# A change to a kernel

A Trainium2 kernel in raw Bass. Each change is traced through the code before it is run; then its result is given, and at the end why.

## The inputs

From the reference program:

~~~python
D_MODEL = 1024
BATCH = 1
SEQ = 512
DEPTH = 1
DEC_BATCH = 8
DEC_SEQ = 8
PAST_LEN = 4096
PAGE_SIZE = 128
D_MIX = D_MODEL
D_CONV = D_MIX // 2
D_POOL = D_MIX - D_CONV
CONV_HEADS = 8
CONV_WIDTH = 31
POOL_WINDOWS = (2, 4, 8, 16)
POOL_GROUPS = len(POOL_WINDOWS)
POOL_GROUP_DIM = D_POOL // POOL_GROUPS
POOL_MAX = max(POOL_WINDOWS)
D_FF = 2816
N_MOD = 9
HALF = 0.5
EPS = 1e-6
kernel_name = "hybrid_conformer_conv_multiscale_pool_decoder_step"
_drawn_inputs = setup_inputs
def setup_inputs(seed: int = 0) -> dict:
    key = jax.random.key(seed)
    ks = jax.random.split(key, 26)
    def nrm(k, shape, scale=1.0):
        return jax.random.normal(k, shape, jnp.float32) * scale
    def gain(k, shape):
        return 1.0 + nrm(k, shape, 0.05)
    return {
        "x_prompt": nrm(ks[0], (BATCH, SEQ, D_MODEL)),
        "x_sample": nrm(ks[1], (DEC_BATCH, DEC_SEQ, D_MODEL)),
        "state_conv": nrm(ks[2], (DEPTH, DEC_BATCH, CONV_WIDTH - 1, D_CONV), 0.5),
        "state_pool": nrm(ks[3], (DEPTH, DEC_BATCH, POOL_MAX - 1, D_POOL)),
        "c_prompt": nrm(ks[4], (BATCH, D_MODEL)),
        "c_sample": nrm(ks[5], (DEC_BATCH, D_MODEL)),
        "w_ada": nrm(ks[6], (DEPTH, D_MODEL, N_MOD * D_MODEL), 0.02),
        "b_ada": nrm(ks[7], (DEPTH, N_MOD * D_MODEL), 0.01),
        "g_ffn1": gain(ks[8], (DEPTH, D_MODEL)),
        "w_ffn1_up": nrm(ks[9], (DEPTH, D_MODEL, 2 * D_FF), D_MODEL ** -0.5),
        "w_ffn1_down": nrm(ks[10], (DEPTH, D_FF, D_MODEL), D_FF ** -0.5),
        "g_mix": gain(ks[11], (DEPTH, D_MODEL)),
        "w_in": nrm(ks[12], (DEPTH, D_MODEL, 2 * D_CONV + D_POOL), D_MODEL ** -0.5),
        "w_dw": nrm(ks[13], (DEPTH, CONV_WIDTH, D_CONV), CONV_WIDTH ** -0.5),
        "b_dw": nrm(ks[14], (DEPTH, D_CONV), 0.01),
        "ln_g": gain(ks[15], (DEPTH, D_CONV)),
        "ln_b": nrm(ks[16], (DEPTH, D_CONV), 0.01),
        "w_pool": nrm(ks[17], (DEPTH, POOL_GROUPS, POOL_GROUP_DIM, POOL_GROUP_DIM), POOL_GROUP_DIM ** -0.5),
        "pool_scale": gain(ks[18], (DEPTH, D_POOL)),
        "w_out": nrm(ks[19], (DEPTH, D_MIX, D_MODEL), D_MIX ** -0.5),
        "g_ffn2": gain(ks[20], (DEPTH, D_MODEL)),
        "w_ffn2_up": nrm(ks[21], (DEPTH, D_MODEL, 2 * D_FF), D_MODEL ** -0.5),
        "w_ffn2_down": nrm(ks[22], (DEPTH, D_FF, D_MODEL), D_FF ** -0.5),
        "g_final": gain(ks[23], (D_MODEL,)),
    }
def setup_inputs(seed=0):
    import zlib
    import numpy as np
    out = dict(_drawn_inputs(seed))
    spreads = {}
    factors = {'b_ada': 3.86,
     'g_ffn1': 5.841,
     'b_dw': 8.0,
     'ln_g': 27.686,
     'ln_b': 200.0,
     'pool_scale': 21.685,
     'g_ffn2': 6.014}
    for name, (base, spread) in spreads.items():
        noise = np.random.default_rng([zlib.crc32(name.encode()), seed]).standard_normal(out[name].shape)
        drawn = base * np.exp(spread * noise) if base else spread * noise
        out[name] = __import__('jax').numpy.asarray(drawn.astype(out[name].dtype))
    for name, factor in factors.items():
        out[name] = (out[name] * factor).astype(out[name].dtype)
    return out
~~~

## The kernel

This version passes the check below. Parts that the changes do not touch are left out, as marked.

~~~python
from contextlib import ExitStack
import concourse.bass as bass
from concourse import mybir
F32 = mybir.dt.float32
F32R = mybir.dt.float32r
ALU = mybir.AluOpType
ACT = mybir.ActivationFunctionType
P = 128
D_MODEL = 1024
SEQ = 512
DEC_BATCH = 8
DEC_SEQ = 8
# ... lines 13 to 16 left out
POOL_MAX = max(WINDOWS)
D_FF = 2816
N_MOD = 9
EPS = 1e-6
KD = D_MODEL // P
CONV_CHUNKS = D_CONV // P
GROUPS = len(WINDOWS)
ROWS = 1 + DEC_BATCH
TOKENS = SEQ + DEC_SEQ * DEC_BATCH
# ... lines 26 to 31 stand in the diff
FFN1 = 0
GLU = FFN1 + FFN_UNITS
POOL_IN = GLU + CONV_CHUNKS
OUT = POOL_IN + GROUPS // 2
FFN2 = OUT + KD // 2
UNITS = FFN2 + FFN_UNITS
CONV_PAD = WIDTH - 1
POOL_PAD = POOL_MAX - 1
# ... lines 40 to 46 left out
ADA_QUARTERS = 4
ADA_N = D_MODEL // 4
SHIFT = (0, 3, 6)
SCALE = (1, 4, 7)
GATE = (2, 5, 8)
V_ADA, V_G, V_GF = 0, 72, 96
V_LNG, V_LNB, V_BDW, V_PSC = 104, 108, 112, 116
# ... lines 54 to 56 left out
def trunk(nc, x_in, w_units, w_ada, w_pool, vectors, conv_state, pool_state,
          y_out, conv_p_out, pool_p_out, conv_s_out, pool_s_out):
    ctx = ExitStack()
    with ctx:
        def sb(name, shape, dt=F32):
            return ctx.enter_context(nc.sbuf_tensor(name, shape, dt))
        def sem(name):
            return ctx.enter_context(nc.semaphore(name))
        with nc.sbuf_tensor("h_hi", [P, 8, TOKENS], F32R) as h_hi, \
                nc.sbuf_tensor("h_lo", [P, 8, TOKENS], F32R) as h_lo:
# ... lines 67 to 76 left out
        ctx.enter_context(nc.sbuf_tensor("h_room", [P, 2 * 8 * TOKENS], F32))
        x = sb("x", [P, KD, TOKENS])
        hm_hi = sb("hm_hi", [P, KD, TOKENS], F32R)
        hm_lo = sb("hm_lo", [P, KD, TOKENS], F32R)
        w_raw = sb("w_raw", [P, 2, UNIT])
        w_hi = sb("w_hi", [P, 2, UNIT], F32R)
        w_lo = sb("w_lo", [P, 2, UNIT], F32R)
        ada_raw = sb("ada_raw", [P, ADA_SLOTS, 2, D_MODEL])
        vec = sb("vec", [P, V_ALL])
# ... lines 86 to 92 stand in the diff
        sil = sb("sil", [P, TOKENS])
        full = sb("full", [P, 2, TOKENS])
        sq = sb("sq", [P, 2, TOKENS])
        acc = sb("acc", [P, TOKENS])
        rstd = sb("rstd", [P, TOKENS])
        gated = sb("gated", [P, 2, HALF_STEPS * DEC_BATCH * 2])
        conv_s = sb("conv_s", [P, CONV_CHUNKS, CONV_S])
        pool_s = sb("pool_s", [P, GROUPS, POOL_S])
        wp_raw = sb("wp_raw", [P, GROUPS * P])
# ... lines 102 to 112 stand in the diff
        state_out, y_sent = sem("state_out"), sem("y_sent")
        zeroed, ident_zero, ident_ready, consts_ready, cond_ready = (
            sem("zeroed"), sem("ident_zero"), sem("ident_ready"), sem("consts_ready"), sem("cond_ready"))
        ada_used, ada_copied, ada_turned = sem("ada_used"), sem("ada_copied"), sem("ada_turned")
        mod_step, mod_ready = sem("mod_step"), sem("mod_ready")
        w_hi_ready, w_lo_ready = sem("w_hi_ready"), sem("w_lo_ready")
        tile_done = (sem("tile_a_done"), sem("tile_b_done"))
        tile_read = (sem("tile_a_read"), sem("tile_b_read"))
        h_hi_ready, h_lo_ready = sem("h_hi_ready"), sem("h_lo_ready")
# ... lines 122 to 129 stand in the diff
        wp_hi_ready, wp_lo_ready = sem("wp_hi_ready"), sem("wp_lo_ready")
        pooled_hi_ready, pooled_lo_ready = sem("pooled_hi_ready"), sem("pooled_lo_ready")
        pmix_done, pmix_hi_ready, pmix_lo_ready = sem("pmix_done"), sem("pmix_hi_ready"), sem("pmix_lo_ready")
        ln_sum_done, ln_centred, ln_sq_ready, ln_var_mm = (
            sem("ln_sum_done"), sem("ln_centred"), sem("ln_sq_ready"), sem("ln_var_mm"))
        ln_std_ready, ln_rstd_ready, ln_scaled = sem("ln_std_ready"), sem("ln_rstd_ready"), sem("ln_scaled")
        vmix_full, vmix_hi_ready, vmix_lo_ready = sem("vmix_full"), sem("vmix_hi_ready"), sem("vmix_lo_ready")
        def halves(ps):
            return ps[:, :, 0:HALF]
        def by_half(t):
            return t.rearrange("p (h n) -> p h n", h=2)
        def prompt(t):
            return t[:, :, 0:HALF_PROMPT]
        def sample(t):
            return t[:, :, HALF_PROMPT:HALF]
        def steps(t):
            return t.rearrange("p h (t b) -> p h t b", b=DEC_BATCH)
        def over_steps(rows):
            return rows.unsqueeze(1).unsqueeze(1).broadcast_to([P, 2, HALF_STEPS, DEC_BATCH])
        def split2(t):
            return t.rearrange("p (h n) -> p h n", h=2)
        def col(a, n=1):
            return vec[:, a:a + n]
        def ffn_parts(first_unit, ffn):
            u, out = first_unit, []
            for part, n in enumerate(FF_PARTS):
                before = ffn * sum(FF_PARTS) + sum(FF_PARTS[:part])
                tiles_before = ffn * (len(FF_PARTS) + 1) * KD + part * KD
                out.append((part, n, u, u + n, before, tiles_before))
                u += n + KD // 2
            return out
        FFNS = (ffn_parts(FFN1, 0), ffn_parts(FFN2, 1))
# ... lines 162 to 175 stand in the diff
            sp.dma_start(vec[:], vectors).then_inc(vec_in, 16)
            for c in range(0, KD, 2):
                sp.dma_start(x[:, c:c + 2, :], x_in[:, c:c + 2, :]).then_inc(x_in_sem, 16)
            for a in range(2 * ADA_QUARTERS):
# ... lines 180 to 182 left out
            for u in range(2):
                sp.dma_start(w_raw[:, u, :], w_units[u]).then_inc(w_raw_ready[u], 16)
            sp.dma_start(conv_s[:, :, 0:CONV_PAD * DEC_BATCH], conv_state).then_inc(state_in, 16)
            sp.dma_start(pool_s[:, :, 0:POOL_PAD * DEC_BATCH], pool_state).then_inc(state_in, 16)
            sp.dma_start(wp_raw[:], w_pool).then_inc(wp_in, 16)
            with sp.Fori(1, UNITS // 2) as i:
                for side in range(2):
                    sp.wait_ge(w_lo_ready, i * 2 + (side - 1))
                    sp.dma_start(w_raw[:, side, :], w_units[i * 2 + side]).then_inc(w_raw_ready[side], 16)
            for c in range(KD):
                sp.wait_ge(y_ready, c + 1)
                sp.dma_start(y_out[:, c, :], x[:, c, :]).then_inc(y_sent, 16)
            sp.wait_ge(y_sent, 16 * KD)
# ... lines 196 to 206 stand in the diff
                        k = 2 * q + kk
                        for g in range(4):
                            mm = pe.matmul(ada_ps[32 * g:32 * g + 32, s % 2, 0:ADA_N], cond[:, k, :],
                                           ada_raw[:, a % ADA_SLOTS, kk, ADA_N * g:ADA_N * (g + 1)],
                                           start=(k == 0), stop=(k == KD - 1))
                    mm.then_inc(ada_used, 1)
            def ada_turn(s):
                pe.wait_ge(ada_copied, s + 1)
                pe.wait_ge(ident_ready, 1)
                if s >= 2:
                    pe.wait_ge(mod_ready, s - 1)
                for j in range(2):
                    mm = pe.transpose(ada_ps[:, s % 2, ADA_N + P * j:ADA_N + P * (j + 1)],
                                      ada_rows[:, P * j:P * (j + 1)], ident[:])
                mm.then_inc(ada_turned, 1)
            def passes(ps, w_slot, block_col, hi, lo, k, first, last):
                cols = slice(block_col * P, (block_col + 1) * P)
                for n, (w, r) in enumerate(((w_hi, hi), (w_hi, lo), (w_lo, hi))):
                    for h in range(2):
# ... lines 226 to 237 stand in the diff
                pe.wait_ge(w_lo_ready, u + 1)
                for t in range(2):
                    if not first:
                        pe.wait_ge(tile_read[t], u)
                for k in range(KD):
                    pe.wait_ge(*arrive(k))
                    for t in range(2):
                        mm = passes(tiles[t], side, 2 * k + t, hi, lo, k, k == 0, k == KD - 1)
                        if k == KD - 1:
# ... lines 247 to 285 stand in the diff
            ada_products(6)
            ada_products(7)
            ada_turn(6)
            ada_turn(7)
            pe.wait_ge(wp_lo_ready, 1)
            for g in range(GROUPS):
# ... lines 292 to 294 left out
                for n, (w, r) in enumerate(((wp_hi, pooled_hi), (wp_hi, pooled_lo), (wp_lo, pooled_hi))):
                    for h in range(2):
                        mm = pe.matmul(stat_ps[:, h, 0:HALF], w[:, g * P:(g + 1) * P],
# ... lines 298 to 300 left out
            for c in range(CONV_CHUNKS):
                pe.wait_ge(conv_tap, 2 * WIDTH * (c + 1))
                for h in range(2):
                    mm = pe.matmul(stat_ps[:, h, 0:HALF], ones[:], v[:, c, HALF * h:HALF * (h + 1)],
                                   start=(c == 0), stop=(c == CONV_CHUNKS - 1))
            mm.then_inc(ln_sum_done, 1)
            pe.wait_ge(mod_ready, 8)
            for c in range(CONV_CHUNKS):
                pe.wait_ge(ln_sq_ready, c + 1)
                for h in range(2):
                    mm = pe.matmul(ada_ps[:, h, 0:HALF], ones[:], sq[:, c % 2, HALF * h:HALF * (h + 1)],
                                   start=(c == 0), stop=(c == CONV_CHUNKS - 1))
                mm.then_inc(ln_var_mm, 1)
            unit_by_chunk(OUT, 0, hm_hi, hm_lo, lambda k: (pmix_lo_ready, k + 1) if k < GROUPS
# ... lines 315 to 325 stand in the diff
                act.wait_ge(ada_used, a - ADA_SLOTS + 1)
                act.dma_start(ada_raw[:, a % ADA_SLOTS], w_ada[a]).then_inc(ada_raw_ready[a % ADA_SLOTS], 16)
            def ada_load_first(s):
                for q in range(ADA_SLOTS):
                    ada_load(ADA_QUARTERS * s + q)
            def ada_copy(s):
                act.wait_ge(ada_used, ADA_QUARTERS * (s + 1))
# ... lines 333 to 335 left out
            def split_hi(u, side, first=False):
                act.wait_ge(w_raw_ready[side], 16 * (u // 2 + 1) if isinstance(u, int) else (u - side) * 8 + 16)
                if not first:
# ... lines 339 to 359 stand in the diff
                nc.scalar.activation(by_half(sil[:]), halves(tile_a), ACT.Silu).then_inc(tile_read[0], 1)
                act.wait_ge(tile_read[1], u + 1)
                nc.scalar.activation(h_hi[:, local, :], full[:, side, :], ACT.Copy).then_inc(h_hi_ready, 1)
# ... lines 363 to 390 stand in the diff
                                 ACT.Silu).then_inc(cond_ready, 1)
            for c in range(KD):
                square(0, c)
            root(0)
            ada_copy(0)
# ... lines 396 to 411 stand in the diff
            act.wait_ge(wp_in, 16)
            act.wait_ge(tile_done[1], GLU)
            nc.scalar.activation(wp_hi[:], wp_raw[:], ACT.Copy).then_inc(wp_hi_ready, 1)
            for c in range(CONV_CHUNKS):
                u = GLU + c
                act.wait_ge(tile_done[0], u + 1)
                if c:
                    act.wait_ge(tile_read[1], u)
                nc.scalar.activation(by_half(sil[:]), halves(tile_a), ACT.Sigmoid).then_inc(tile_read[0], 1)
# ... lines 421 to 437 left out
            def pool_scale(g):
# ... lines 439 to 445 left out
                nc.scalar.activation(sample(m), split2(s[:, POOL_P + POOL_PAD * DEC_BATCH:]), ACT.Copy,
                                     scale=1.0 / w).then_inc(scaled_ready, 1)
# ... lines 448 to 484 left out
            nc.scalar.activation(by_half(acc[:]), halves(ada_ps), ACT.Sqrt, scale=1.0 / D_CONV,
                                 bias=eps).then_inc(ln_std_ready, 1)
            def vmix_buffer(c):
                return (full, sq)[c // 2][:, c % 2, :]
            def vmix_round(c):
                act.wait_ge(vmix_full, c + 1)
                nc.scalar.activation(hm_hi[:, GROUPS + c, :], vmix_buffer(c), ACT.Copy).then_inc(vmix_hi_ready, 1)
            for c in range(CONV_CHUNKS):
                act.wait_ge(ln_scaled, c + 1)
                nc.scalar.activation(vmix_buffer(c), v[:, c, :], ACT.Silu, scale=col(V_LNG + c),
                                     bias=col(V_LNB + c)).then_inc(vmix_full, 1)
# ... lines 496 to 511 stand in the diff
            mod_steps = [0]
            def mod_evacuate(s):
                dve.wait_ge(ada_turned, s + 1)
                dve.wait_ge(vec_in, 16)
                for j in range(2):
                    rows = ada_ps[:, s % 2, ADA_N + P * j:ADA_N + P * (j + 1)].rearrange("p (g r) -> p g r", g=4)[:, :, 0:ROWS]
                    bias = col(V_ADA + KD * s, KD).rearrange("p (g j) -> p g j", j=2)[:, :, j:j + 1]
                    ins = nc.vector.tensor_tensor(
                        mod[:, s].rearrange("p (g j) r -> p g j r", j=2)[:, :, j, :], rows,
                        bias.broadcast_to([P, 4, ROWS]), ALU.add)
                if s not in SCALE and s not in (GATE[0], GATE[2]):
                    ins.then_inc(mod_ready, 1)
                    dve.wait_ge(mod_ready, s + 1)
                    return
                ins.then_inc(mod_step, 1)
                mod_steps[0] += 1
                dve.wait_ge(mod_step, mod_steps[0])
                if s in SCALE:
                    n = SCALE.index(s)
                    g = col(V_G + KD * n, KD).unsqueeze(2).broadcast_to([P, KD, ROWS])
                    nc.vector.scalar_tensor_tensor(gain[:, n], mod[:, s], 1.0, g, ALU.add, ALU.mult).then_inc(mod_ready, 1)
                else:
# ... lines 534 to 574 stand in the diff
                nc.vector.tensor_tensor(by_half(full[:, side, :]), by_half(sil[:]), halves(tile_b),
                                        ALU.mult).then_inc(tile_read[1], 1)
                dve.wait_ge(h_hi_ready, before + local + 1)
                nc.vector.tensor_tensor(h_lo[:, local, :], full[:, side, :], h_hi[:, local, :].bitcast(F32),
                                        ALU.subtract).then_inc(h_lo_ready, 1)
            def residual(u, m, t, e, s):
                ps = tiles[t]
                xm = by_half(x[:, m, :]) if isinstance(m, int) else by_half(x[:, bass.ds(m, 1), :].rearrange("p o n -> p (o n)"))
# ... lines 583 to 593 left out
            def down_unit(u, i, e0, s):
                for t in range(2):
                    residual(u, i * 2 + t, t, e0 + i * 2 + t, s)
            def down_and_squares(first_unit, e0, s, n):
                for i in range(KD // 2):
                    u = first_unit + i
                    residual(u, 2 * i, 0, e0 + 2 * i, s)
                    if i:
                        add_square(n, 2 * i - 1)
                    residual(u, 2 * i + 1, 1, e0 + 2 * i + 1, s)
# ... lines 604 to 632 stand in the diff
                if c == 0:
                    dve.wait_ge(pads_ready, 1)
                    dve.wait_ge(state_in, 32)
                dve.wait_ge(tile_read[0], u + 1)
                dve.wait_ge(tile_done[1], u + 1)
                s = by_half(sil[:])
                nc.vector.tensor_tensor(split2(conv_p[:, c, CONV_PAD:]), prompt(s), prompt(tile_b),
                                        ALU.mult)
                nc.vector.tensor_tensor(split2(conv_s[:, c, CONV_PAD * DEC_BATCH:]), sample(s), sample(tile_b),
                                        ALU.mult).then_inc(tile_read[1], 1)
# ... lines 643 to 686 left out
            for c in range(CONV_CHUNKS):
                vc = by_half(v[:, c, :])
                nc.vector.scalar_tensor_tensor(vc, halves(stat_ps), -1.0 / D_CONV, vc, ALU.mult,
                                               ALU.add).then_inc(ln_centred, 1)
            dve.wait_ge(ln_std_ready, 1)
            dve.wait_ge(pmix_lo_ready, GROUPS)
            nc.vector.reciprocal(rstd[:], acc[:]).then_inc(ln_rstd_ready, 1)
            dve.wait_ge(ln_rstd_ready, 1)
            for c in range(CONV_CHUNKS):
                nc.vector.tensor_tensor(v[:, c, :], v[:, c, :], rstd[:], ALU.mult).then_inc(ln_scaled, 1)
            for c in range(CONV_CHUNKS):
                dve.wait_ge(vmix_hi_ready, c + 1)
                nc.vector.tensor_tensor(hm_lo[:, GROUPS + c, :], (full, sq)[c // 2][:, c % 2, :],
# ... lines 700 to 710 stand in the diff
            def split_lo(u, side):
# ... lines 712 to 722 stand in the diff
                        split_lo(i * 2 + side, side)
            nc.gpsimd.memset(cond[:], 0.0).then_inc(zeroed, 1)
            nc.gpsimd.memset(ident[:], 0.0).then_inc(ident_zero, 1)
# ... lines 726 to 742 stand in the diff
            for u in range(GLU + 2, GLU + 6):
                split_lo(u, u % 2)
            pool.wait_ge(wp_hi_ready, 1)
            nc.gpsimd.tensor_tensor(wp_lo[:], wp_raw[:], wp_hi[:].bitcast(F32), ALU.subtract).then_inc(wp_lo_ready, 1)
            def window_sums(g):
                pool.wait_ge(tile_read[g % 2], POOL_IN + g // 2 + 1)
                src_p, src_s = pool_p[:, g, :], pool_s[:, g, :]
                for level in range(g + 1):
                    d = 1 << level
                    first = 2 * d - 1
# ... lines 753 to 783 left out
            for g in range(GROUPS):
                if g % 2 == 0:
                    split_lo(OUT + g // 2, g // 2)
                window_sums(g)
                window_means(g)
            for g in range(GROUPS):
                pool.wait_ge(pmix_hi_ready, g + 1)
                nc.gpsimd.tensor_tensor(hm_lo[:, g, :], full[:, g % 2, :], hm_hi[:, g, :].bitcast(F32),
# ... lines 792 to 799 stand in the diff
    k = w.shape[0] // P
    blocks = w.reshape(k, P, w.shape[1] // P, P)
    out = np.zeros((len(tiles), P, UNIT), w.dtype)
    for n, (a, b) in enumerate(tiles):
# ... lines 804 to 806 left out
def ffn_units(up, down):
    import numpy as np
    n_hidden, first, units = D_FF // P, 0, []
# ... lines 810 to 815 left out
def to_halves(xp, xs):
    import numpy as np
    steps = xs.transpose(1, 0, 2).reshape(2, HALF_STEPS * DEC_BATCH, -1)
# ... lines 819 to 871 left out
~~~

## The check

Each version is built for the chip and then run in the instruction-level simulator with its race detector on. The run must end, and the outputs must be finite and agree with the reference within bounds. A version can fail by a data race, a semaphore race, a deadlock, NaN or inf, wrong values, a read of memory that it has not written, or a refusal by the build. The simulator fills memory that was never written with NaN and refuses most reads of bytes that still belong to an earlier tile.

## Change 1, to the kernel above

~~~diff
--- before.py
+++ after.py
@@ -26,6 +26,7 @@
 HALF = TOKENS // 2
 HALF_PROMPT = SEQ // 2
 HALF_STEPS = DEC_SEQ // 2
+TOKEN_BLOCKS = -(-TOKENS // P)
 UNIT = 16 * P
 FF_PARTS = (8, 8, 6)
 FFN_UNITS = sum(FF_PARTS) + len(FF_PARTS) * KD // 2
@@ -86,7 +87,8 @@
         cond = sb("cond", [P, KD, 32])
         ident = sb("ident", [P, P])
         ones = sb("ones", [P, P])
-        small = sb("small", [P, 16])
+        small = sb("small", [P, POOL_PAD + 2])
+        rms = sb("rms", [P, 2, TOKEN_BLOCKS])
         ada_rows = sb("ada_rows", [P, ADA_N])
         mod = sb("mod", [P, N_MOD, KD, ROWS])
         gain = sb("gain", [P, 3, KD, ROWS])
@@ -102,11 +104,13 @@
         pooled_hi = sb("pooled_hi", [P, 2, TOKENS], F32R)
         pooled_lo = sb("pooled_lo", [P, 2, TOKENS], F32R)
         mean_in = [acc, rstd]
-        eps = small[:, 15:16]
+        eps, scrap = small[:, POOL_PAD:POOL_PAD + 1], small[:, POOL_PAD + 1:POOL_PAD + 2]
         def bank2(name):
             return ctx.enter_context(nc.psum_tensor(name, [P, 2, 512], F32))
         tile_a, tile_b, stat_ps, ada_ps = (bank2(n) for n in ("tile_a", "tile_b", "stat_ps", "ada_ps"))
         tiles = (tile_a, tile_b)
+        r_ps = stat_ps.rearrange("p h n -> p (h n)")[:, 0:TOKENS]
+        sums_ps = stat_ps[:, 1, 512 - TOKEN_BLOCKS:512]
         vec_in, x_in_sem, state_in, wp_in = sem("vec_in"), sem("x_in_sem"), sem("state_in"), sem("wp_in")
         w_raw_ready = [sem("w_raw_ready0"), sem("w_raw_ready1")]
         ada_raw_ready = [sem(f"ada_raw_ready{n}") for n in range(ADA_SLOTS)]
@@ -122,8 +126,10 @@
         gate_tmp, x_ready = sem("gate_tmp"), sem("x_ready")
         sq_ready, sq_used, stat_done, std_ready, rstd_ready = (
             sem("sq_ready"), sem("sq_used"), sem("stat_done"), sem("std_ready"), sem("rstd_ready"))
+        r_ready, norm_s1, norm_s2 = sem("r_ready"), sem("norm_s1"), sem("norm_s2")
         norm_t, norm_fs, norm_f = sem("norm_t"), sem("norm_fs"), sem("norm_f")
-        hm_hi_ready, hm_lo_ready, y_ready = sem("hm_hi_ready"), sem("hm_lo_ready"), sem("y_ready")
+        hm_hi_ready, y_ready = sem("hm_hi_ready"), sem("y_ready")
+        hm_lo_ready = (sem("hm_lo_even_ready"), sem("hm_lo_odd_ready"))
         pads_ready, conv_tap = sem("pads_ready"), sem("conv_tap")
         pool_in_ready, pool_step, window_ready, scaled_ready, pooled_ready = (
             sem("pool_in_ready"), sem("pool_step"), sem("window_ready"), sem("scaled_ready"), sem("pooled_ready"))
@@ -162,14 +168,21 @@
         OUT_TILES = len(FF_PARTS) * KD
         NORM_TILES = (0, OUT_TILES, OUT_TILES + KD, 2 * OUT_TILES + KD)
         def pairs(eng, count, body, first=0):
-            if count // 2 - first <= 0:
-                return
-            with eng.Fori(first, count // 2) as i:
+            if count // 2 - first == 1:
                 for side in range(2):
-                    body(i * 2 + side, side)
-        def first_pair(body):
-            for side in range(2):
-                body(side, side)
+                    body(2 * first + side, side)
+            elif count // 2 > first:
+                with eng.Fori(first, count // 2) as i:
+                    for side in range(2):
+                        body(i * 2 + side, side)
+        def pairs_and(eng, count, body, between, first=0):
+            for stop in sorted(set(between) | {count // 2}):
+                pairs(eng, 2 * stop, body, first)
+                first = max(first, stop)
+                if stop in between:
+                    between[stop]()
+        def lo_at(n, c):
+            return hm_lo_ready[c % 2], KD // 2 * n + c // 2 + 1
         block = ctx.enter_context(nc.Block())
         @block.sync
         def _(sp):
@@ -196,11 +209,11 @@
             sp.wait_ge(state_out, 16 * 4)
         @block.tensor
         def _(pe):
-            def ada_products(s):
+            def ada_products(s, first=0, last=ADA_QUARTERS):
                 pe.wait_ge(cond_ready, 1)
-                if s >= 2:
+                if s >= 2 and first == 0:
                     pe.wait_ge(ada_copied, s - 1)
-                for q in range(ADA_QUARTERS):
+                for q in range(first, last):
                     a = ADA_QUARTERS * s + q
                     pe.wait_ge(ada_raw_ready[a % ADA_SLOTS], 16 * (a // ADA_SLOTS + 1))
                     for kk in range(2):
@@ -226,12 +239,15 @@
                         mm = pe.matmul(ps[:, h, 0:HALF], w[:, w_slot, cols], r[:, k, HALF * h:HALF * (h + 1)],
                                        start=(first and n == 0), stop=(last and n == 2))
                 return mm
-            def unit(u, side, kc, hi, lo, first=False):
+            def unit(u, side, kc, hi, lo, hidden=None):
                 pe.wait_ge(w_lo_ready, u + 1)
+                if hidden is not None:
+                    pe.wait_ge(h_lo_ready, hidden - 1)
                 for t in range(2):
-                    if not first:
-                        pe.wait_ge(tile_read[t], u)
+                    pe.wait_ge(tile_read[t], u)
                     for k in range(kc):
+                        if hidden is not None and t == 0 and k == kc - 1:
+                            pe.wait_ge(h_lo_ready, hidden)
                         mm = passes(tiles[t], side, 2 * k + t, hi, lo, k, k == 0, k == kc - 1)
                     mm.then_inc(tile_done[t], 1)
             def unit_by_chunk(u, side, hi, lo, arrive, first=False):
@@ -247,39 +263,47 @@
                             mm.then_inc(tile_done[t], 1)
             def column_sums(n):
                 pe.wait_ge(consts_ready, 1)
-                pe.wait_ge(sq_used, KD * (n + 1))
-                for h in range(2):
-                    mm = pe.matmul(stat_ps[:, h, 0:HALF], ones[:], acc[:, HALF * h:HALF * (h + 1)],
-                                   start=True, stop=True)
-                mm.then_inc(stat_done, 1)
-            def ffn(f, norm, after_first=None, after_up=(), before_up=()):
+                pe.wait_ge(sq_used, (KD - 1) * (n + 1))
+                pe.wait_ge(sq_ready, KD * (n + 1))
+                token_sums([acc[:], sq[:, 1, :]]).then_inc(stat_done, 1)
+            def token_sums(parts):
+                for j in range(TOKEN_BLOCKS):
+                    first = min(P * j, TOKENS - P)
+                    for n, part in enumerate(parts):
+                        mm = pe.matmul(sums_ps[:, j:j + 1], part[:, first:first + P], ones[:, 0:1],
+                                       start=(n == 0), stop=(n == len(parts) - 1))
+                return mm
+            def spread(n):
+                pe.wait_ge(ident_ready, 1)
+                pe.wait_ge(rstd_ready, n + 1)
+                for j in range(TOKEN_BLOCKS):
+                    first = max(0, P * (j + 1) - TOKENS)
+                    mm = pe.transpose(r_ps[:, P * j:P * (j + 1) - first],
+                                      rms[first:, 1, j:j + 1].broadcast_to([P - first, P]), ident[first:, first:])
+                mm.then_inc(r_ready, 1)
+            def ffn(f, norm, between):
                 for part, n, up, down, before, _ in FFNS[f]:
-                    if part:
-                        before_up[part]()
-                        pairs(pe, n, lambda i, side: unit(up + i, side, KD, hm_hi, hm_lo))
-                    else:
-                        unit_by_chunk(up, 0, hm_hi, hm_lo, lambda k: (hm_lo_ready, KD * norm + k + 1), first=(up == 0))
+                    if part == 0:
+                        unit_by_chunk(up, 0, hm_hi, hm_lo, lambda k: lo_at(norm, k), first=(up == 0))
                         unit(up + 1, 1, KD, hm_hi, hm_lo)
-                        after_first()
-                        pairs(pe, n, lambda i, side: unit(up + i, side, KD, hm_hi, hm_lo), first=1)
-                    after_up[part]()
-                    def down_unit(i, side):
-                        pe.wait_ge(h_lo_ready, before + n)
-                        unit(down + i, side, n, h_hi, h_lo)
-                    pairs(pe, KD // 2, down_unit)
-            def nothing():
-                pass
+                    pairs_and(pe, n, lambda i, side: unit(up + i, side, KD, hm_hi, hm_lo), between[part],
+                              first=(part == 0))
+                    pairs(pe, KD // 2, lambda i, side: unit(down + i, side, n, h_hi, h_lo, hidden=before + n))
             ada_products(0)
             column_sums(0)
             ada_products(1)
+            spread(0)
             ada_turn(0)
             ada_turn(1)
-            ffn(0, 0, after_first=lambda: ada_products(2),
-                before_up=(None, lambda: ada_products(3), lambda: ada_products(4)),
-                after_up=(lambda: ada_turn(2), lambda: ada_turn(3), lambda: ada_turn(4)))
-            ada_products(5)
+            ffn(0, 0, ({1: lambda: ada_products(2, 0, 3), 2: lambda: ada_products(2, 3), 4: lambda: ada_turn(2)},
+                       {0: lambda: ada_products(3, 0, 3), 1: lambda: ada_products(3, 3), 4: lambda: ada_turn(3)},
+                       {0: lambda: ada_products(4, 0, 3), 1: lambda: ada_products(4, 3), 3: lambda: ada_turn(4)}))
+            ada_products(5, 0, 2)
             column_sums(1)
-            unit_by_chunk(GLU, 0, hm_hi, hm_lo, lambda k: (hm_lo_ready, KD + k + 1))
+            ada_products(5, 2, 3)
+            spread(1)
+            ada_products(5, 3)
+            unit_by_chunk(GLU, 0, hm_hi, hm_lo, lambda k: lo_at(1, k))
             ada_turn(5)
             unit(GLU + 1, 1, KD, hm_hi, hm_lo)
             pairs(pe, POOL_IN + 2 - GLU, lambda i, side: unit(GLU + i, side, KD, hm_hi, hm_lo), first=1)
@@ -315,11 +339,14 @@
                           else (vmix_lo_ready, k - GROUPS + 1))
             unit(OUT + 1, 1, KD, hm_hi, hm_lo)
             pairs(pe, KD // 2, lambda i, side: unit(OUT + i, side, KD, hm_hi, hm_lo), first=1)
-            ada_products(8)
+            ada_products(8, 0, 2)
             column_sums(2)
-            ffn(1, 2, after_first=lambda: ada_turn(8), before_up=(None, nothing, nothing),
-                after_up=(nothing, nothing, nothing))
+            ada_products(8, 2, 3)
+            spread(2)
+            ada_products(8, 3)
+            ffn(1, 2, ({1: lambda: ada_turn(8)}, {}, {}))
             column_sums(3)
+            spread(3)
         @block.scalar
         def _(act):
             def ada_load(a):
@@ -339,21 +366,29 @@
                     act.wait_ge(tile_done[1], u - 1)
                 nc.scalar.activation(w_hi[:, side, :], w_raw[:, side, :], ACT.Copy).then_inc(w_hi_ready, 1)
             def square(n, c):
-                q = KD * n + c
                 if n == 0:
                     act.wait_ge(x_in_sem, 16 * KD // 2)
                 else:
                     act.wait_ge(x_ready, NORM_TILES[n] - KD + c + 1)
-                if q >= 2:
-                    act.wait_ge(sq_used, q - 1)
+                if c >= 2:
+                    act.wait_ge(sq_used, (KD - 1) * n + c - 1)
                 nc.scalar.activation(sq[:, c % 2, :], x[:, c, :], ACT.Square).then_inc(sq_ready, 1)
+            def load_table(function):
+                act.wait_ge(consts_ready, 1)
+                nc.scalar.activation(scrap, eps, function)
             def root(n):
                 act.wait_ge(stat_done, n + 1)
-                act.wait_ge(consts_ready, 1)
-                nc.scalar.activation(by_half(acc[:]), halves(stat_ps), ACT.Sqrt, scale=1.0 / D_MODEL,
+                nc.scalar.activation(rms[:, 0, :], sums_ps, ACT.Sqrt, scale=1.0 / D_MODEL,
                                      bias=eps).then_inc(std_ready, 1)
             def round_hm(n, c):
-                act.wait_ge(norm_f, KD * n + c + 1)
+                q = KD * n + c
+                act.wait_ge(norm_t, q + 1)
+                if c >= 2:
+                    act.wait_ge(*lo_at(n, c - 2))
+                nc.scalar.activation(prompt(by_half(full[:, c % 2, :])), prompt(by_half(sq[:, c % 2, :])),
+                                     ACT.Identity, bias=mod[:, SHIFT[n], c, 0:1]).then_inc(norm_f, 1)
+                act.wait_ge(norm_f, q + 1)
+                act.wait_ge(norm_fs, q + 1)
                 nc.scalar.activation(hm_hi[:, c, :], full[:, c % 2, :], ACT.Copy).then_inc(hm_hi_ready, 1)
             def up_unit(u, side, local, before):
                 act.wait_ge(tile_done[0], u + 1)
@@ -363,28 +398,27 @@
                 split_hi(u + 2, side)
             def norm(n, next_unit):
                 root(n)
+                split_hi(next_unit, next_unit % 2, first=next_unit < 2)
+                load_table(ACT.Silu if n != 1 else ACT.Sigmoid)
                 for c in range(KD):
                     round_hm(n, c)
-                split_hi(next_unit, next_unit % 2, first=next_unit < 2)
-            def ffn(f, norm_after, hooks):
+            def ffn(f, norm_after, between):
                 for part, n, up, down, before, _ in FFNS[f]:
-                    if part == 0:
-                        first_pair(lambda i, side: up_unit(up + i, side, i, before))
-                        hooks[0]()
-                        pairs(act, n, lambda i, side: up_unit(up + i, side, i, before), first=1)
-                    else:
-                        hooks[part]()
-                        pairs(act, n, lambda i, side: up_unit(up + i, side, i, before))
+                    pairs_and(act, n, lambda i, side: up_unit(up + i, side, i, before), between[part])
                     if part < len(FF_PARTS) - 1:
                         pairs(act, KD // 2, lambda i, side: split_hi(down + i + 2, side))
                     else:
-                        for i in range(KD // 2):
-                            square(norm_after, 2 * i)
-                            square(norm_after, 2 * i + 1)
-                            if down + i + 2 < UNITS and i < KD // 2 - 1:
-                                split_hi(down + i + 2, i % 2)
-            def nothing():
-                pass
+                        squares(norm_after, down)
+            def squares(n, first_unit):
+                for i in range(KD // 2):
+                    if i == KD // 2 - 1:
+                        load_table(ACT.Sqrt)
+                    square(n, 2 * i)
+                    square(n, 2 * i + 1)
+                    if first_unit + i + 2 < UNITS and i < KD // 2 - 1:
+                        split_hi(first_unit + i + 2, i % 2)
+            def ada_last_quarter(s):
+                ada_load(ADA_QUARTERS * s + ADA_QUARTERS - 1)
             act.wait_ge(vec_in, 16)
             act.wait_ge(zeroed, 1)
             nc.scalar.activation(cond[:, :, 0:ROWS], vec[:, V_COND:V_ALL].rearrange("p (k r) -> p k r", r=ROWS),
@@ -396,16 +430,17 @@
             ada_copy(1)
             ada_load_first(2)
             split_hi(0, 0, first=True)
+            load_table(ACT.Silu)
             for c in range(KD):
                 round_hm(0, c)
             split_hi(1, 1, first=True)
-            def ada_next(s, more=True):
-                ada_load(ADA_QUARTERS * s + ADA_QUARTERS - 1)
+            def ada_next(s):
                 ada_copy(s)
-                if more:
-                    ada_load_first(s + 1)
-            ffn(0, 1, (lambda: ada_next(2), lambda: ada_next(3), lambda: ada_next(4)))
-            ada_load(ADA_QUARTERS * 6 - 1)
+                ada_load_first(s + 1)
+            ffn(0, 1, ({1: lambda: ada_last_quarter(2), 2: lambda: ada_next(2)},
+                       {1: lambda: ada_last_quarter(3), 2: lambda: ada_next(3)},
+                       {1: lambda: ada_last_quarter(4), 2: lambda: ada_next(4)}))
+            ada_last_quarter(5)
             norm(1, GLU + 1)
             ada_copy(5)
             ada_load_first(6)
@@ -496,16 +531,12 @@
                 if c:
                     vmix_round(c - 1)
             vmix_round(CONV_CHUNKS - 1)
-            for i in range(KD // 2):
-                square(2, 2 * i)
-                square(2, 2 * i + 1)
-                if i < KD // 2 - 1:
-                    split_hi(OUT + i + 2, i % 2)
-            ada_load(ADA_QUARTERS * 9 - 1)
+            squares(2, OUT)
+            ada_last_quarter(8)
             norm(2, FFN2 + 1)
             ada_copy(8)
             act.wait_ge(state_out, 16 * 4)
-            ffn(1, 3, (nothing, nothing, nothing))
+            ffn(1, 3, ({}, {}, {}))
             root(3)
         @block.vector
         def _(dve):
@@ -534,41 +565,48 @@
                     nc.vector.tensor_scalar(mod[:, s], mod[:, s], 0.5, None, ALU.mult).then_inc(mod_ready, 1)
                 dve.wait_ge(mod_ready, s + 1)
             def add_square(n, c):
-                q = KD * n + c
-                dve.wait_ge(sq_ready, q + 1)
+                if 0 < c < KD - 1:
+                    dve.wait_ge(sq_ready, KD * n + c + 1)
                 if c == 1:
                     nc.vector.tensor_tensor(acc[:], sq[:, 0, :], sq[:, 1, :], ALU.add).then_inc(sq_used, 2)
-                elif c > 1:
-                    dve.wait_ge(sq_used, q)
+                elif 1 < c < KD - 1:
+                    dve.wait_ge(sq_used, (KD - 1) * n + c)
                     nc.vector.tensor_tensor(acc[:], acc[:], sq[:, c % 2, :], ALU.add).then_inc(sq_used, 1)
             def inverse(n):
                 dve.wait_ge(std_ready, n + 1)
-                nc.vector.reciprocal(rstd[:], acc[:]).then_inc(rstd_ready, 1)
-                dve.wait_ge(rstd_ready, n + 1)
-            def scale_x(n, c):
-                nc.vector.tensor_tensor(sq[:, c % 2, :], x[:, c, :], rstd[:], ALU.mult).then_inc(norm_t, 1)
-            def modulate(n, c):
-                q = KD * n + c
-                t, f = by_half(sq[:, c % 2, :]), by_half(full[:, c % 2, :])
-                dve.wait_ge(norm_t, q + 1)
-                if c >= 2:
-                    dve.wait_ge(hm_lo_ready, q - 1)
-                nc.vector.tensor_tensor(steps(sample(f)), steps(sample(t)), over_steps(gain[:, n, c, 1:ROWS]),
-                                        ALU.mult).then_inc(norm_fs, 1)
-                nc.vector.tensor_scalar(prompt(f), prompt(t), gain[:, n, c, 0:1], mod[:, SHIFT[n], c, 0:1],
-                                        ALU.mult, ALU.add)
-                dve.wait_ge(norm_fs, q + 1)
-                nc.vector.tensor_tensor(steps(sample(f)), steps(sample(f)), over_steps(mod[:, SHIFT[n], c, 1:ROWS]),
-                                        ALU.add).then_inc(norm_f, 1)
+                nc.vector.reciprocal(rms[:, 1, :], rms[:, 0, :]).then_inc(rstd_ready, 1)
             def apply_norm(n):
-                inverse(n)
-                scale_x(n, 0)
+                dve.wait_ge(r_ready, n + 1)
+                r = by_half(r_ps)
+                def scale_samples(c):
+                    if c >= 2:
+                        dve.wait_ge(norm_fs, KD * n + c - 1)
+                    nc.vector.tensor_tensor(sample(by_half(sq[:, c % 2, :])), sample(by_half(x[:, c, :])), sample(r),
+                                            ALU.mult).then_inc(norm_s1, 1)
+                def low(c):
+                    dve.wait_ge(hm_hi_ready, KD * n + c + 1)
+                    nc.vector.tensor_tensor(hm_lo[:, c, :], full[:, c % 2, :], hm_hi[:, c, :].bitcast(F32),
+                                            ALU.subtract).then_inc(hm_lo_ready[0], 1)
+                scale_samples(0)
                 for c in range(KD):
+                    q = KD * n + c
+                    t, f = by_half(sq[:, c % 2, :]), by_half(full[:, c % 2, :])
+                    if c >= 2:
+                        dve.wait_ge(norm_f, q - 1)
+                    nc.vector.scalar_tensor_tensor(prompt(t), prompt(by_half(x[:, c, :])), gain[:, n, c, 0:1],
+                                                   prompt(r), ALU.mult, ALU.mult).then_inc(norm_t, 1)
+                    dve.wait_ge(norm_s1, q + 1)
+                    nc.vector.tensor_tensor(steps(sample(t)), steps(sample(t)), over_steps(gain[:, n, c, 1:ROWS]),
+                                            ALU.mult).then_inc(norm_s2, 1)
                     if c + 1 < KD:
-                        if c >= 1:
-                            dve.wait_ge(norm_f, KD * n + c)
-                        scale_x(n, c + 1)
-                    modulate(n, c)
+                        scale_samples(c + 1)
+                    if c >= 2:
+                        dve.wait_ge(*lo_at(n, c - 2))
+                    dve.wait_ge(norm_s2, q + 1)
+                    nc.vector.tensor_tensor(steps(sample(f)), steps(sample(t)),
+                                            over_steps(mod[:, SHIFT[n], c, 1:ROWS]), ALU.add).then_inc(norm_fs, 1)
+                    if c % 2:
+                        low(c - 1)
             def up_unit(u, side, local, before):
                 dve.wait_ge(tile_done[1], u + 1)
                 dve.wait_ge(tile_read[0], u + 1)
@@ -604,29 +642,21 @@
                     if i:
                         add_square(n, 2 * i)
                 add_square(n, KD - 1)
-            def ffn(f, gate, norm_after, hooks):
+            def ffn(f, gate, norm_after, between):
                 for part, n, up, down, before, e0 in FFNS[f]:
-                    if part == 0:
-                        first_pair(lambda i, side: up_unit(up + i, side, i, before))
-                        hooks[0]()
-                        pairs(dve, n, lambda i, side: up_unit(up + i, side, i, before), first=1)
-                        hooks[1]()
-                    else:
-                        pairs(dve, n, lambda i, side: up_unit(up + i, side, i, before))
-                        hooks[part + 1]()
+                    pairs_and(dve, n, lambda i, side: up_unit(up + i, side, i, before), between[part])
                     if part < len(FF_PARTS) - 1:
                         pairs(dve, KD // 2, lambda i, side: down_unit(down + i, i, e0, gate))
                     else:
                         down_and_squares(down, e0, gate, norm_after)
-            def nothing():
-                pass
+                inverse(norm_after)
             for c in range(KD):
                 add_square(0, c)
+            inverse(0)
             mod_evacuate(0)
             mod_evacuate(1)
-            dve.wait_ge(mod_ready, 2)
             apply_norm(0)
-            ffn(0, GATE[0], 1, (nothing, lambda: mod_evacuate(2), lambda: mod_evacuate(3), lambda: mod_evacuate(4)))
+            ffn(0, GATE[0], 1, ({4: lambda: mod_evacuate(2)}, {4: lambda: mod_evacuate(3)}, {3: lambda: mod_evacuate(4)}))
             apply_norm(1)
             def glu(c):
                 u = GLU + c
@@ -700,11 +730,12 @@
                                         hm_hi[:, GROUPS + c, :].bitcast(F32), ALU.subtract).then_inc(vmix_lo_ready, 1)
             dve.wait_ge(mod_ready, 8)
             down_and_squares(OUT, OUT_TILES, GATE[1], 2)
+            inverse(2)
             apply_norm(2)
-            ffn(1, GATE[2], 3, (lambda: mod_evacuate(8), nothing, nothing, nothing))
-            inverse(3)
+            ffn(1, GATE[2], 3, ({1: lambda: mod_evacuate(8)}, {}, {}))
+            dve.wait_ge(r_ready, 4)
             for c in range(KD):
-                nc.vector.scalar_tensor_tensor(x[:, c, :], x[:, c, :], col(V_GF + c), rstd[:], ALU.mult,
+                nc.vector.scalar_tensor_tensor(x[:, c, :], x[:, c, :], col(V_GF + c), r_ps, ALU.mult,
                                                ALU.mult).then_inc(y_ready, 1)
         @block.gpsimd
         def _(pool):
@@ -712,11 +743,23 @@
                 pool.wait_ge(w_hi_ready, u + 1)
                 nc.gpsimd.tensor_tensor(w_lo[:, side, :], w_raw[:, side, :], w_hi[:, side, :].bitcast(F32),
                                         ALU.subtract).then_inc(w_lo_ready, 1)
-            def hm_lows(n):
-                for c in range(KD):
+            def hm_lows(n, next_unit):
+                side = next_unit % 2
+                def half(m):
+                    cols = slice(m * UNIT // 2, (m + 1) * UNIT // 2)
+                    return nc.gpsimd.tensor_tensor(w_lo[:, side, cols], w_raw[:, side, cols],
+                                                   w_hi[:, side, cols].bitcast(F32), ALU.subtract)
+                if n:
+                    pool.wait_ge(w_hi_ready, next_unit + 1)
+                    half(0)
+                for c in range(1, KD, 2):
                     pool.wait_ge(hm_hi_ready, KD * n + c + 1)
                     nc.gpsimd.tensor_tensor(hm_lo[:, c, :], full[:, c % 2, :], hm_hi[:, c, :].bitcast(F32),
-                                            ALU.subtract).then_inc(hm_lo_ready, 1)
+                                            ALU.subtract).then_inc(hm_lo_ready[1], 1)
+                if n == 0:
+                    pool.wait_ge(w_hi_ready, next_unit + 1)
+                    half(0)
+                half(1).then_inc(w_lo_ready, 1)
             def split_pairs(first, last):
                 with pool.Fori(first // 2, last // 2) as i:
                     for side in range(2):
@@ -726,17 +769,16 @@
             nc.gpsimd.memset(ones[:], 1.0)
             for t in range(POOL_PAD):
                 nc.gpsimd.memset(small[:, t:t + 1], 1.0 / (t + 1))
+            nc.gpsimd.memset(scrap, 0.0)
             nc.gpsimd.memset(eps, EPS).then_inc(consts_ready, 1)
             pool.wait_ge(ident_zero, 1)
             nc.gpsimd.affine_select(out=ident[:], in_=ident[:], compare_op=ALU.not_equal, fill=1.0, base=0,
                                     pattern=[[-1, P]], channel_multiplier=1).then_inc(ident_ready, 1)
             split_lo(0, 0)
-            hm_lows(0)
-            split_lo(1, 1)
+            hm_lows(0, 1)
             split_pairs(2, GLU)
             split_lo(GLU, 0)
-            hm_lows(1)
-            split_lo(GLU + 1, 1)
+            hm_lows(1, GLU + 1)
             pool.wait_ge(tile_done[1], GLU)
             nc.gpsimd.memset(conv_p[:, :, 0:CONV_PAD], 0.0)
             nc.gpsimd.memset(pool_p[:, :, 0:POOL_PAD], 0.0).then_inc(pads_ready, 1)
@@ -792,8 +834,7 @@
                                         ALU.subtract).then_inc(pmix_lo_ready, 1)
             for u in range(OUT + 2, FFN2 + 1):
                 split_lo(u, u % 2)
-            hm_lows(2)
-            split_lo(FFN2 + 1, 1)
+            hm_lows(2, FFN2 + 1)
             split_pairs(FFN2 + 2, UNITS)
 def column_units(w, tiles):
     import numpy as np
~~~

### Trace

1. The diff in order.
 - `TOKEN_BLOCKS` = ceil(576/128) = 5. `small` is [P, 17], with eps at column 15 and scrap at 16. New `rms` is [P,2,5].
 - `r_ps` is flat stat_ps 0:576; `sums_ps` is bank 1 columns 507:512.
 - New semaphores are `r_ready, norm_s1, norm_s2`; `hm_lo_ready` becomes an even/odd pair.
 - `pairs`, `pairs_and` and `lo_at` replace `first_pair`.
 - PE: split `ada_products`, `unit(hidden=)`, `token_sums`, `spread`, new hooks.
 - ACT: `square` counts, `load_table`, `root` on rms, `round_hm` with a bias add, earlier `split_hi`.
 - DVE: `add_square` stops at chunk 6, small `inverse`, rewritten `apply_norm`.
 - Pool: odd lows only, one weight split in halves, scrap memset.

2. Squares. `add_square` increments sq_used by 2 at c=1 and by 1 at c=2..6, so 7 per norm, matching `(KD - 1) * (n + 1)`. ACT at c=2 waits 7n+1 (value 7n+2 after the first add), at c=7 waits 7n+6, which is the add of chunk 5, the last reader of slot 1. Chunk 7 sits in sq slot 1; `pe.wait_ge(sq_ready, KD * (n + 1))` covers PE's read of `sq[:, 1, :]`. All eight chunks are summed once.

3. Token sums. Blocks start at 0,128,256,384 and min(512,448)=448. Each matmul has K=128, M=128, N=1, and gives the sum for token first+p at partition p. Could `start` of block j+1 damage block j? The Trainium skill's PSUM page says `first_mm` clears bits and keeps data over the bank; each group of two closes before the next opens. It closes.

4. Spread. Blocks 0..3 write r_ps columns 0..511, all in bank 0. For j=4, first = 64: input `rms[64:, 1, 4:5]` broadcast to [64,128], identity [64:,64:], output [128,64] at 512:576. Partition 64+i holds token 448+64+i = 512+i, correct. Both operands start at partition 64, a legal row tile. Could row tiles of different kinds collide? Block 3 writes bank 0 and block 4 writes bank 1, so no. PE rewrites stat_ps only after `rstd_ready`, hence after ACT read sums_ps through `std_ready`. The rows of rms are all written before each read.

5. DVE readers of r_ps. `prompt(r)` covers 0..255 and 288..543 over contiguous banks. Each instruction has one PSUM input (`x` and `gain` are in SBUF), within the limit of one PSUM tensor input. The next PE writes to stat_ps come after tile units that wait on DVE's later `tile_read`.

6. `apply_norm` by hand, n=0. scale_samples(0) gives norm_s1=1. c=0: norm_t=1; wait norm_s1 1; norm_s2=1; scale_samples(1); wait norm_s2 1; norm_fs=1. c=1: norm_t=2, norm_s2=2; scale_samples(2) waits norm_fs 1, whose reader of slot 0 is finished; norm_fs=2; low(0) waits hm_hi_ready 1, which needs only norm_t 1 and norm_fs 1. c=2: the prompt write waits norm_f 1 (ACT has read slot 0); the sample write of full waits even count 1. c=3: waits norm_f 2 and odd count 1; Pool's low of chunk 1 needs hm_hi_ready 2, available. low(2) waits hm_hi_ready 3. c=7: waits norm_f 6 and odd count 3; low(6) waits 7. No cycle.

7. Is full reused early by ACT? `act.wait_ge(*lo_at(n, c - 2))` holds its write until chunk c-2 is lowered. At c=0,1 norm_t comes from DVE after its previous full reads, and Pool's pmix reads precede the OUT matmuls. The Copy waits both `norm_f` and `norm_fs`, so both column sets are present. The shift column is in mod before norm_t: `mod_evacuate` waits its own mod_ready.

8. The lo semaphores. Even is incremented by DVE only, odd by Pool only; four of each per norm, and `lo_at` gives 4n + c//2 + 1. For n=2, c=7 that is 12, matching three norms. No mixed incrementer.

9. Pool halves. n=0: odd lows first, then w_hi_ready 2; ACT issues split_hi(1) after the rounds. n=1: Pool waits w_hi_ready 36 first, and ACT's `norm` issues split_hi(35) before `round_hm`. That split waits tile_done[1] ≥ 34, met because FFN1's units end before column_sums(1). The halves are 0:1024 and 1024:2048, with one increment after the second; each core works its own partitions in order, so the count covers both.

10. Ada hooks. PE part 0: units 0,1, products quarters 8..10, units 2,3, quarter 11, units 4..7, turn(2). ACT: pair 0, load 11 waiting ada_used 9, pair 1, copy(2) waiting ada_used 12, first loads of 3. Quarter 11 needs only ACT past pair 0, whose tiles are complete. Part 1, stop 0: `pairs(…,0)` runs nothing, then quarters 12..14, loaded in part 0. Part 2 with n=6 has stops 1,2,3 on ACT and turn(4) at 3. Quarter 23 needs ada_used 21, reached by `ada_products(5, 0, 2)` before column_sums(1); quarter 35 needs 33, likewise reached. Slot s%2 in ada_ps alternates; product 4 in bank 0 comes after part 1's down units, which wait on DVE past mod_evacuate(2). Lines inside `ada_copy` are left out; if it waits for the previous turn, the turns still come early enough (turn(0) needs spread(0), fed by root(0), issued before copy(0)).

11. Hidden units. `hidden - 1` covers chunks 0..kc-2 of h_lo; `hidden` is awaited before k = kc-1 at t=0, before either tile reads it. h_hi is implied, since DVE's low waits h_hi_ready. This closes.

12. Table loads. scrap is set by Pool before eps's `consts_ready`, which `load_table` waits on. Is the repeated ACT write of scrap unordered? Between two loads ACT waits on results of its own later instructions, for instance stat_done after sq_ready, and that queue is FIFO. eps for root(0) is covered through PE's consts_ready wait ahead of stat_done.

13. Ends. `inverse` runs for norms 0,1,2,3 once each; spread(3) gives r_ready 4, which DVE awaits before the final scaling. `pairs` unrolls one pair with integers, and unit parity holds since 0,12,24,34,44 are all even.

14. Forecast: no fault appears. The riskiest new accesses are the two-engine writes of full, closed by `act.wait_ge(norm_fs, q + 1)` and the `lo_at` waits, and the partial transpose with a step-0 operand, whose acceptance by the builder the Trainium skill does not say.

Verdict before the run: it passes the check (chance of passing: 83 in 100).

### Result

The version passed the check.

## Why change 1 passed

A near version failed with a data race:

~~~text
RaceCondition: Single-core race (core 0)
READ(ident) without proper synchronization with prior op WRITE(ident) which is Pool instruction #26, but this READ is only synchronized with Pool instructions through #24.
Prior Instruction I-8236 :  PL TensorScalarAffineSelect out=[dt.float32@ident_set:[[128, 128], [1, 128]]] in=[R[Pool_val_1065353216_8237], dt.float32@ident_set:[[128, 128], [1, 128]]] base=0 pattern=[[-1, 128]] channel_multiplier=1 compare_op=AluOpType.not_equal fill_value=nan  update:S[ident_ready]++1
[cut]
~~~

From that version to this one:

~~~diff
--- before.py
+++ after.py
@@ -275,4 +275,5 @@
                 return mm
             def spread(n):
+                pe.wait_ge(ident_ready, 1)
                 pe.wait_ge(rstd_ready, n + 1)
                 for j in range(TOKEN_BLOCKS):
@@ -565,5 +566,6 @@
                 dve.wait_ge(mod_ready, s + 1)
             def add_square(n, c):
-                dve.wait_ge(sq_ready, KD * n + c + 1)
+                if 0 < c < KD - 1:
+                    dve.wait_ge(sq_ready, KD * n + c + 1)
                 if c == 1:
                     nc.vector.tensor_tensor(acc[:], sq[:, 0, :], sq[:, 1, :], ALU.add).then_inc(sq_used, 2)
~~~

The place most easily broken is the first use of `ident`. `spread(0)` now transposes with `ident[first:, first:]` before `ada_turn(0)`, whose `pe.wait_ge(ident_ready, 1)` had protected the earlier kernel's first use. `pe.wait_ge(ident_ready, 1)` at the head of `spread` supplies the order.

`rstd_ready` does not replace it. That chain runs from PE's column sums through ACT's root and DVE's reciprocal. Its only printed Pool links are signals such as `consts_ready`, which fires on the eps memset, ahead of Pool's `affine_select`.

The near version lacks the wait in `spread`. Its message names Pool #26, the `TensorScalarAffineSelect` that updates `ident_ready`, and a READ(ident) covered only through Pool #24, likely the eps memset. The message does not name the reader; `spread(0)`'s transpose is likely, as the first PE read of `ident`.

The deciding rule comes from the message and the code: a cross-engine read needs synchronization that reaches the writing instruction (here Pool #26), and an increment on an earlier instruction of that engine does not reach it. The other differing hunk drops DVE waits on `sq_ready`. Chunk 0 stays covered by the wait at chunk 1, since ScalarE is strict FIFO by the Trainium skill's PSUM page, and chunk 7 by PE's wait in `column_sums`.

The trace in hindsight. Step 4 came nearest to deciding: it checks the partial transpose's shape, start partition and banks, but never asks who writes `ident` before `spread(0)`, and no step names `ident_ready`. Step 2 correctly closes the removed `sq_ready` waits, with seven `sq_used` increments per norm. Step 10 rests on the left-out body of `ada_copy` and on `ADA_SLOTS`, whose value is not printed; its 9, 21 and 33 fit a value of 3. The pass settles the doubt in step 14 about the step-0 transpose operand for the build and the simulator; a chip is not run.

To carry over. When a change adds an earlier reader of a constant built by another engine, check that the reader's waits cover the constant's last write, since an older wait may now come after the first read and another constant's signal may fire too soon.
